# A change to a kernel

A Trainium2 kernel in Tile. Each change is traced through the code before it is run; then its result is given, and at the end why.

## The inputs

From the reference program:

~~~python
D_MODEL = 1024
BATCH = 1
SEQ = 1024
DEPTH = 1
N_MIXERS = 2
N_FNET_LAYERS = (DEPTH + N_MIXERS - 1) // N_MIXERS
N_SSD_LAYERS = DEPTH // N_MIXERS
LN_EPS = 1e-5
DEEPNORM_ALPHA = (2.0 * DEPTH) ** 0.25
DEEPNORM_BETA = (8.0 * DEPTH) ** -0.25
FN_WIDTH = D_MODEL
FN_GROUPS = 8
FN_GROUP_DIM = FN_WIDTH // FN_GROUPS
SSM_EXPAND = 2
D_INNER = SSM_EXPAND * D_MODEL
HEAD_DIM = 64
N_SSM_HEADS = D_INNER // HEAD_DIM
SSM_GROUPS = 8
HEADS_PER_GROUP = N_SSM_HEADS // SSM_GROUPS
D_STATE = 128
SSM_CONV = 5
CHUNK = 128
CONV_DIM = D_INNER + 2 * SSM_GROUPS * D_STATE
D_IN_PROJ = D_INNER + CONV_DIM + 2 * N_SSM_HEADS
D_FF = 2816
FF_CONV = 3
kernel_name = "bidir_fnet_ssd_hybrid_deepnorm"
~~~

The reference program's inputs, by name, type and shape:

~~~text
x: float32 [1, 1024, 1024]
emb_ln_g: float32 [1024]
emb_ln_b: float32 [1024]
fn_w_in: float32 [1, 1024, 1024]
fn_b_in: float32 [1, 1024]
fn_w_out: float32 [1, 1024, 1024]
fn_b_out: float32 [1, 1024]
ssd_w_in: float32 [0, 1024, 6208]
ssd_conv_w: float32 [0, 5, 4096]
ssd_conv_b: float32 [0, 4096]
ssd_a_log_fwd: float32 [0, 32]
ssd_a_log_bwd: float32 [0, 32]
ssd_dt_bias_fwd: float32 [0, 32]
ssd_dt_bias_bwd: float32 [0, 32]
ssd_d: float32 [0, 32]
ssd_norm_g: float32 [0, 2048]
ssd_w_out: float32 [0, 2048, 1024]
ln_tok_g: float32 [1, 1024]
ln_tok_b: float32 [1, 1024]
ff_w_up: float32 [1, 1024, 5632]
ff_conv_w: float32 [1, 3, 5632]
ff_conv_b: float32 [1, 5632]
ff_w_down: float32 [1, 2816, 1024]
ln_ffn_g: float32 [1, 1024]
ln_ffn_b: float32 [1, 1024]
~~~

## The kernel

This version passes the check below. Parts that the changes do not touch are left out, as marked.

~~~python
import math
from contextlib import ExitStack
import numpy as np
import concourse.bass as bass
import concourse.tile as tile
from concourse import mybir
from concourse._compat import with_exitstack
F32 = mybir.dt.float32
F32R = mybir.dt.float32r
AF = mybir.ActivationFunctionType
ALU = mybir.AluOpType
P = 128
SEQ = 1024
D = 1024
KT = D // P
G = 8
GD = 128
DFF = 2816
NF = DFF // P
HALF = 512
NFREQ = 514
EPS = 1e-5
ALPHA = 2.0 ** 0.25
def parts(v):
    w = np.ascontiguousarray(v, np.float64).astype(np.float32)
    u = w.view(np.uint32).astype(np.uint64)
    u = (u + 0x7FF + ((u >> 12) & 1)) & 0xFFFFF000
    hi = u.astype(np.uint32).view(np.float32)
    return hi, (np.asarray(v, np.float64) - hi).astype(np.float32)
def constants():
    j = np.arange(1, 64)
    d = np.arange(GD)
    s = 1.0 / math.sqrt(GD)
    ang = 2.0 * np.pi * ((d[:, None] * j[None, :]) % GD) / GD
    ctab = np.concatenate(
        [np.cos(ang), np.ones((GD, 1)), np.where(d % 2 == 0, 1.0, -1.0)[:, None], np.sin(ang)], axis=1
    ) * s
    n = np.arange(HALF)
    k = np.arange(HALF + 1)
    a2 = 2.0 * np.pi * ((n[:, None] * k[None, :]) % SEQ) / SEQ
    cc = np.zeros((HALF, NFREQ))
    cc[:, : HALF + 1] = np.cos(a2) / 32.0
    ss = np.sin(a2[:, :HALF]) / 32.0
    ss[:, 0] = 0.0
    ss[0] = 0.0
    alt = np.zeros((P, NFREQ))
    alt[0, : HALF + 1] = np.where(k % 2 == 0, -1.0, 1.0) / 32.0
    for r in (32, 64, 96):
        alt[r] = alt[0]
    dlt = np.zeros((40, 2))
    dlt[:8, 0] = 32.0
    dlt[32:40, 0] = 32.0
    msk = np.zeros((8, 520))
    for g in range(8):
        msk[g, 2 * g : 2 * g + 2] = 1.0
        msk[g, 16 + 63 * g : 16 + 63 * (g + 1)] = 1.0
    m0 = np.ones((P, 1))
    m0[0] = 0.0
    small = np.concatenate([ctab, np.eye(P), m0, np.full((P, 2), -0.5)], axis=1)
    f = np.float32
    return {
        "c_small": small.astype(f),
        "c_cos": np.stack([v.reshape(4, P, NFREQ) for v in parts(cc)], axis=2),
        "c_sin": np.stack([v.reshape(4, P, HALF) for v in parts(ss)], axis=2),
        "c_alt": alt.astype(f),
        "c_dlt": dlt.astype(f),
        "c_msk": msk.astype(f),
    }
def row_order():
    t = np.arange(HALF)
    r = (SEQ - t) % SEQ
    r[0] = HALF
    return np.concatenate([t, r])
def layout(inp):
    a = {}
    a["x"] = inp["x"][0][row_order()].reshape(8, P, D)
    a["winT"] = inp["fn_w_in"][0].T.reshape(G, GD, D)
    wo = inp["fn_w_out"][0].reshape(G, GD, D)
    a["w1"] = wo[:, 1:64].reshape(4, 126, D)
    a["w2"] = wo[:, :64:-1].reshape(4, 126, D)
    e = wo[:, 0:65:64].reshape(16, D)
    we = np.zeros((80, D), e.dtype)
    for r in (0, 32, 64):
        we[r : r + 16] = e
    a["we"] = we
    up = inp["ff_w_up"][0].reshape(2, KT // 2, P, 2, NF, P)
    a["wup"] = up.transpose(4, 3, 2, 0, 1, 5).reshape(NF, 2, P, D)
    a["wd"] = inp["ff_w_down"][0].reshape(NF, P, D)
    cw = np.concatenate([inp["ff_conv_w"][0], inp["ff_conv_b"][0][None]], axis=0).reshape(4, 2, NF, P)
    a["cols"] = np.concatenate(
        [
            inp["emb_ln_g"].reshape(KT, P).T,
            inp["fn_b_in"][0].reshape(G, P).T,
            inp["ln_tok_g"][0].reshape(KT, P).T,
            inp["ln_tok_b"][0].reshape(KT, P).T,
            cw.transpose(3, 2, 1, 0).reshape(P, NF * 8),
        ],
        axis=1,
    )
    a["rows"] = np.stack(
        [
            inp["emb_ln_g"],
            inp["emb_ln_b"],
            inp["fn_b_out"][0],
            inp["ln_tok_g"][0],
            inp["ln_tok_b"][0],
            inp["ln_ffn_g"][0],
            inp["ln_ffn_b"][0],
        ]
    ).reshape(7, 1, D)
    a.update(constants())
    return {k: np.ascontiguousarray(v) for k, v in a.items()}
@with_exitstack
def encoder_layer(ctx: ExitStack, tc: tile.TileContext, a, out: bass.AP):
    nc = tc.nc
    cpool = ctx.enter_context(tc.tile_pool(name="cpool", bufs=1))
    pool = ctx.enter_context(tc.tile_pool(name="pool", bufs=1))
    ps = ctx.enter_context(tc.tile_pool(name="ps", bufs=8, space=bass.MemoryType.PSUM))
    dram = ctx.enter_context(tc.tile_pool(name="dram", bufs=1, space=bass.MemoryType.DRAM))
    N4, N2 = 46, 7
    def t4(shape, dt, name):
        return pool.tile(shape, dt, name=name, tag="t4", bufs=N4)
    def t2(shape, dt, name):
        return pool.tile(shape, dt, name=name, tag="t2", bufs=N2)
    def st(shape, dt, name):
        return pool.tile(shape, dt, name=name, tag="small", bufs=24)
    def bank(name):
        return ps.tile([P, 512], F32, name=name, tag="bank")
    def raw(ap):
        return ap.bitcast(F32)
    def flat(ap):
        return ap.rearrange("p a b -> p (a b)")
    def lows(lo, src, hi, eng=nc.vector):
        eng.tensor_tensor(out=lo, in0=src, in1=raw(hi), op=ALU.subtract)
    def split(hi, lo, src, eng=nc.vector):
        nc.scalar.copy(out=hi, in_=src)
        lows(lo, src, hi, eng)
    def mm3(outs, lh, ll, rh, rl, first, last, **kw):
        n = len(outs)
        for i in range(n):
            nc.tensor.matmul(outs[i], ll, rh[i], start=first, stop=False, **kw)
        for i in range(n):
            nc.tensor.matmul(outs[i], lh, rl[i], start=False, stop=False, **kw)
        for i in range(n):
            nc.tensor.matmul(outs[i], lh, rh[i], start=False, stop=last, **kw)
    hs = (slice(0, 512), slice(512, 1024))
    small = cpool.tile([P, 2 * P + 3], F32, name="small")
    nc.sync.dma_start(out=small, in_=a["c_small"])
    dft = small[:, 0:P]
    ident = small[:, P : 2 * P]
    m0 = small[:, 2 * P : 2 * P + 1]
    mhalf = small[:, 2 * P + 1 : 2 * P + 3]
    cols = cpool.tile([P, 32 + NF * 8], F32, name="cols")
    nc.sync.dma_start(out=cols, in_=a["cols"])
    def row(i, name):
        t = t4([P, D], F32, name)
        nc.sync.dma_start(out=t, in_=a["rows"][i].broadcast_to([P, D]))
        return t
    def stats(x, name, out):
        bs = st([P, 2, 6], F32, name + "bs")
        for h in range(2):
            nc.vector.bn_stats(out=bs[:, h], in_=x[:, hs[h]])
        nc.vector.bn_aggr(out=out, in_=bs)
    def rstd(mv, name):
        n = mv.shape[1]
        v = st([P, n], F32, name + "v")
        rs = st([P, n], F32, name + "rs")
        nc.vector.tensor_scalar(out=v, in0=mv[:, :, 1], scalar1=EPS, scalar2=None, op0=ALU.add)
        nc.gpsimd.tensor_tensor(out=rs, in0=v, in1=mhalf[:, 0:n], op=ALU.pow)
        return rs
    def center(x, mv, rs, q):
        nc.vector.tensor_scalar(
            out=x, in0=x, scalar1=mv[:, q, 0:1], scalar2=rs[:, q : q + 1], op0=ALU.subtract, op1=ALU.mult
        )
    xt = [None] * 8
    def load_x(i):
        xt[i] = t4([P, D], F32, f"x{i}")
        nc.sync.dma_start(out=xt[i], in_=a["x"][i])
    winT = []
    def load_win(g):
        t = t4([P, D], F32, f"winT{g}")
        nc.sync.dma_start(out=t, in_=a["winT"][g])
        winT.append(t)
# ... lines 184 to 196 left out
    hT = [None] * 4
    gT = [None] * 4
    mvs = [None] * 8
    def pair_stats(t):
        mv = st([P, 2, 2], F32, f"mv{t}")
        for q in range(2):
            stats(xt[t + 4 * q], f"x{t}{q}", mv[:, q])
        mvs[t] = mv, rstd(mv, f"x{t}")
    def pair_center(t):
        f, r = xt[t], xt[4 + t]
        center(f, *mvs[t], 0)
        center(r, *mvs[t], 1)
        e = t4([P, D], F32, f"e{t}")
        o = t4([P, D], F32, f"o{t}")
        if t == 0:
            nc.vector.scalar_tensor_tensor(out=e, in0=r, scalar=m0, in1=f, op0=ALU.mult, op1=ALU.add)
            nc.vector.scalar_tensor_tensor(out=o, in0=f, scalar=m0, in1=r, op0=ALU.mult, op1=ALU.subtract)
        else:
            nc.vector.tensor_tensor(out=e, in0=f, in1=r, op=ALU.add)
            nc.gpsimd.tensor_tensor(out=o, in0=f, in1=r, op=ALU.subtract)
        eo[t] = (e, o)
        hT[t] = [[t4([P, KT, P], F32R, f"hT{t}{z}{l}") for l in range(2)] for z in range(2)]
    def turn(t, z):
        for q in range(2):
            b = bank(f"tr{t}{z}{q}")
            for i in range(4):
                c0 = (q * 4 + i) * P
                nc.tensor.transpose(out=b[:, i * P : (i + 1) * P], in_=eo[t][z][:, c0 : c0 + P], identity=ident)
            k = slice(4 * q, 4 * q + 4)
            split(flat(hT[t][z][0][:, k]), flat(hT[t][z][1][:, k]), b)
    def residual(t):
        for i in (t, 4 + t):
            nc.vector.tensor_tensor(out=xt[i], in0=xt[i], in1=embg, op=ALU.mult)
            nc.gpsimd.tensor_tensor(out=xt[i], in0=xt[i], in1=bout, op=ALU.add)
    wph = [t4([P, D], F32R, f"wph{kt}") for kt in range(KT)]
    wpl = [t4([P, D], F32R, f"wpl{kt}") for kt in range(KT)]
    wps = {}
    def project(kt, g):
        if g % 4 == 0:
            wps[kt] = bank(f"wps{g}{kt}")
        q = g % 4
        nc.tensor.matmul(
            wps[kt][:, q * P : (q + 1) * P], winT[g][:, kt * P : (kt + 1) * P], dft, start=True, stop=True
        )
    def project_done(kt, half, via_pool):
        b, c, sc = wps[kt], hs[half], cols[:, kt : kt + 1]
        nc.scalar.activation(out=wph[kt][:, c], in_=b, func=AF.Identity, scale=sc)
        if via_pool:
            v = t2([P, 512], F32, f"wpv{kt}")
            nc.scalar.activation(out=v, in_=b, func=AF.Identity, scale=sc)
            nc.gpsimd.tensor_tensor(out=wpl[kt][:, c], in0=v, in1=raw(wph[kt][:, c]), op=ALU.subtract)
        else:
            nc.vector.scalar_tensor_tensor(
                out=wpl[kt][:, c], in0=b, scalar=sc, in1=raw(wph[kt][:, c]), op0=ALU.mult, op1=ALU.subtract
            )
    def groups_of(w):
        return w.rearrange("p (g c) -> p g c", c=P)
    def spread(dst, src, q):
        m = slice(16 + 252 * q, 16 + 252 * (q + 1))
        e = slice(8 * q, 8 * q + 8)
        return (
            (dst[:, m].rearrange("p (g c) -> p g c", c=63), src[:, :, 0:63]),
            (dst[:, e].rearrange("p (g c) -> p g c", c=2), src[:, :, 63:65]),
        )
    def even_part(b):
        return b[:, 0:264].rearrange("p (g c) -> p g c", c=66)
    def mix_even(t):
        g = [t4([P, 2, 520], F32R, f"ge{t}"), t4([P, 2, 504], F32R, f"go{t}")]
        gT[t] = g
        be = [bank(f"be{t}{q}") for q in range(2)]
        he, hl = hT[t][0]
        for kt in range(KT):
            mm3(
                [even_part(x) for x in be],
                he[:, kt],
                hl[:, kt],
                [groups_of(wph[kt])[:, 4 * q : 4 * q + 4, 0:66] for q in range(2)],
                [groups_of(wpl[kt])[:, 4 * q : 4 * q + 4, 0:66] for q in range(2)],
                kt == 0,
                kt == KT - 1,
            )
        def done():
            for q in range(2):
                src = even_part(be[q])
                for hi, sr in spread(g[0][:, 0], src, q):
                    nc.scalar.copy(out=hi, in_=sr)
                for (hi, sr), (lo, _) in zip(spread(g[0][:, 0], src, q), spread(g[0][:, 1], src, q)):
                    lows(lo, sr, hi)
        return done
    def mix_odd(t):
        g = gT[t][1]
        bo = bank(f"bo{t}")
        ho, hl = hT[t][1]
        b3 = bo.rearrange("p (g c) -> p g c", c=64)
        for kt in range(KT):
            mm3(
                [b3],
                ho[:, kt],
                hl[:, kt],
                [groups_of(wph[kt])[:, :, 64:128]],
                [groups_of(wpl[kt])[:, :, 64:128]],
                kt == 0,
                kt == KT - 1,
            )
        def done():
            g3 = [g[:, l].rearrange("p (g c) -> p g c", c=63) for l in range(2)]
            split(g3[0], g3[1], b3[:, :, 1:64])
        return done
    hx = t2([P, KT, 65], F32R, "hx")
    ex = t2([P, 520], F32R, "ex")
    nc.gpsimd.memset(raw(hx), 0.0)
    nc.gpsimd.memset(raw(ex), 0.0)
    def mid_row():
        bx = [bank(f"bx{q}") for q in range(2)]
        for kt in range(KT):
            for l, w in enumerate((wph[kt], wpl[kt])):
                for q in range(2):
                    nc.tensor.matmul(
                        even_part(bx[q])[0:65],
                        hx[:, kt],
                        groups_of(w)[:, 4 * q : 4 * q + 4, 0:66],
                        start=kt == 0 and l == 0,
                        stop=kt == KT - 1 and l == 1,
                    )
        return bx
    def mid_done(bx):
        for r0 in (0, 64):
            for q in range(2):
                src = even_part(bx[q])[r0 : r0 + 1]
                for (hi, sr), (lo, _) in zip(
                    spread(ex[r0 : r0 + 1], src, q), spread(ex[r0 + 32 : r0 + 33], src, q)
                ):
                    split(hi, lo, sr)
    bT = cpool.tile([P, G], F32, name="bT")
    def bias_mul(g):
        nc.gpsimd.tensor_tensor(out=winT[g], in0=winT[g], in1=embb, op=ALU.mult)
    def bias_sum(g):
        nc.scalar.activation(out=winT[g], in_=winT[g], func=AF.Identity, accum_out=bT[:, g : g + 1])
    b8 = t2([40, 520], F32R, "b8")
    def bias_block():
# ... lines 337 to 339 left out
        bs8 = t2([8, P], F32, "bs8")
        nc.scalar.copy(out=bs8, in_=bb[:8, :P])
        msk = t2([8, 520], F32, "msk")
        nc.sync.dma_start(out=msk, in_=a["c_msk"])
        nc.gpsimd.memset(raw(b8), 0.0)
        b8f = t2([8, 520], F32, "b8f")
        for w0, cw, s0 in ((0, 2, 63), (16, 63, 0)):
            m = slice(w0, w0 + 8 * cw)
            nc.vector.tensor_tensor(
                out=b8f[:, m].rearrange("p (g c) -> p g c", c=cw),
                in0=msk[:, m].rearrange("p (g c) -> p g c", c=cw),
                in1=bs8[:, s0 : s0 + cw].unsqueeze(1).broadcast_to([8, 8, cw]),
                op=ALU.mult,
            )
        nc.scalar.copy(out=b8[0:8], in_=b8f)
        lows(b8[32:40], b8f, b8[0:8])
    def table(name, src, n):
        tiles = []
        for t in range(4):
            tt = t4([P, 2, n], F32R, f"{name}{t}")
            nc.gpsimd.dma_start(out=tt, in_=src[t])
            tiles.append(tt)
        return tiles
    for g in range(4):
        for kt in range(KT):
            project(kt, g)
    pair_stats(0)
    for kt in range(KT):
# ... lines 368 to 376 left out
    for kt in range(4):
        project_done(kt, 1, False)
    turn(0, 1)
    for kt in range(4, 8):
        for g in range(4, 8):
            project(kt, g)
        project_done(kt, 1, False)
    for g in range(2):
        bias_mul(g)
    pair_center(1)
    for l in range(2):
        nc.scalar.copy(out=hx[:, :, 64 * l : 64 * l + 1], in_=raw(hT[0][1][l][:, :, 0:1]))
    for t in range(4):
        de = mix_even(t)
        if t < 2:
            pair_stats(t + 2)
            for g in range(4 * t + 2, min(4 * t + 6, 8)):
                bias_mul(g)
        if t < 3:
            turn(t + 1, 0)
        de()
        if t < 2:
            pair_center(t + 2)
        do = mix_odd(t)
        if t < 3:
            turn(t + 1, 1)
        do()
        if t < 2:
            for g in range(4 * t, 4 * t + 4):
                bias_sum(g)
        if t == 0:
            embg = row(0, "embg")
            bout = row(2, "bout")
        if t == 1:
            alt = t2([P, NFREQ], F32R, "alt")
            nc.gpsimd.dma_start(out=alt, in_=a["c_alt"])
            dlt = cpool.tile([40, 2], F32R, name="dlt")
            nc.gpsimd.dma_start(out=dlt, in_=a["c_dlt"])
            ctab = table("ct", a["c_cos"], NFREQ)
            nc.scalar.mul(embg, embg, ALPHA)
            nc.vector.scalar_tensor_tensor(out=bout, in0=embb, scalar=ALPHA, in1=bout, op0=ALU.mult, op1=ALU.add)
        if t == 2:
            bx0 = mid_row()
            bias_block()
            mid_done(bx0)
            pte = t2([80, NFREQ], F32R, "pte")
            nc.gpsimd.memset(raw(pte), 0.0)
        if t in (1, 2):
            residual(t - 1)
    wee_f = t4([80, D], F32, "wee_f")
    nc.sync.dma_start(out=wee_f, in_=a["we"])
    wee = t4([80, D], F32R, "wee")
    folds, we, wo = [], [], []
    def fold_load(j):
        ta = t4([126, D], F32, f"w1_{j}")
        tb = t4([126, D], F32, f"w2_{j}")
        nc.sync.dma_start(out=ta, in_=a["w1"][j])
        nc.sync.dma_start(out=tb, in_=a["w2"][j])
        folds.append((ta, tb, t4([126, D], F32, f"wd_{j}")))
    def fold_sums(j):
        ta, tb, td = folds[j]
        nc.vector.tensor_tensor(out=td, in0=ta, in1=tb, op=ALU.subtract)
        nc.gpsimd.tensor_tensor(out=ta, in0=ta, in1=tb, op=ALU.add)
    def fold_split(j, lst, src):
        w = [t4([126, D], F32R, f"wf{len(we)}{len(wo)}{l}") for l in range(2)]
        split(w[0], w[1], src)
        lst.append(w)
    blocks = [slice(0, 128)] + [slice(16 + 126 * j, 142 + 126 * j) for j in range(4)]
    cs = (slice(0, 258), slice(258, 514))
    pt, qt = [], []
    def dft_cos(bi):
        sl = blocks[bi]
        m = sl.stop - sl.start
        bp = [bank(f"bp{bi}{q}") for q in range(2)]
        o2 = [bp[0][:m, 0:258], bp[1][:m, 0:256]]
        for t in range(4):
            ge = gT[t][0]
            mm3(
                o2,
                ge[:, 0, sl],
                ge[:, 1, sl],
                [ctab[t][:, 0, c] for c in cs],
                [ctab[t][:, 1, c] for c in cs],
                t == 0,
                False,
            )
        nc.tensor.matmul(bp[0][:m, 0:2], b8[:, sl], dlt, start=False, stop=False)
        for q in range(2):
            nc.tensor.matmul(o2[q], ex[:, sl], alt[:, cs[q]], start=False, stop=True)
        if bi == 0:
            w = pte
            for q in range(2):
                s16 = o2[q][0:16]
                nc.scalar.copy(out=w[0:16, cs[q]], in_=s16)
                lows(w[32:48, cs[q]], s16, w[0:16, cs[q]])
                nc.scalar.copy(out=w[64:80, cs[q]], in_=s16)
        else:
            w = t4([126, 2, NFREQ], F32R, f"pt{bi}")
            for q in range(2):
                split(w[:, 0, cs[q]], w[:, 1, cs[q]], o2[q])
        pt.append(w)
    def dft_sin(j):
        sl = slice(126 * j, 126 * (j + 1))
        bq = bank(f"bq{j}")
        for t in range(4):
            g = gT[t][1]
            mm3([bq[:126]], g[:, 0, sl], g[:, 1, sl], [stab[t][:, 0]], [stab[t][:, 1]], t == 0, t == 3)
        w = t4([126, 2, HALF], F32R, f"qt{j}")
        split(w[:, 0], w[:, 1], bq[:126])
        qt.append(w)
    for j in range(4):
        fold_load(j)
    stab = table("sn", a["c_sin"], HALF)
    for bi in range(5):
        dft_cos(bi)
        if bi == 0:
            nc.scalar.copy(out=wee, in_=wee_f)
        if bi < 4:
            fold_sums(bi)
        if bi:
            fold_split(bi - 1, wo, folds[bi - 1][2])
        if bi == 1:
            nc.vector.tensor_tensor(out=wee[64:80], in0=wee_f[64:80], in1=raw(wee[64:80]), op=ALU.subtract)
    q5 = t2([126, 5, 65], F32R, "q5")
    nc.gpsimd.memset(raw(q5), 0.0)
    for j in range(4):
        for l in range(2):
            nc.scalar.copy(out=q5[:, j, 64 * l : 64 * l + 1], in_=raw(pt[j + 1][:, l, HALF : HALF + 1]))
    nc.scalar.copy(out=q5[0:80, 4, 0:1], in_=raw(pt[0][:, HALF : HALF + 1]))
    for j in range(4):
        dft_sin(j)
        fold_split(j, we, folds[j][0])
        if j < 2:
            residual(j + 2)
    h1d = dram.tile([8, P, D], F32, name="h1d")
    vt = [[[t4([P, 2, 512], F32, f"v{q}{k2}{s}") for s in range(2)] for k2 in range(2)] for q in range(2)]
    def mid_out():
        b5 = [bank(f"b5{h}") for h in range(2)]
        for j in range(4):
            for l in range(2):
                for h in range(2):
                    nc.tensor.matmul(b5[h][0:65], q5[:, j], we[j][l][:, hs[h]], start=j == 0 and l == 0, stop=False)
        for h in range(2):
            nc.tensor.matmul(b5[h][0:65], q5[0:80, 4], wee[:, hs[h]], start=False, stop=True)
            z = xt[4][0:1, hs[h]]
            for r0 in (0, 64):
                nc.vector.tensor_tensor(out=z, in0=b5[h][r0 : r0 + 1], in1=z, op=ALU.add)
    def out_sin(t):
        kc = slice(t * P, (t + 1) * P)
        bv = [bank(f"bv{t}{h}") for h in range(2)]
        for j in range(4):
            mm3(
                bv,
                qt[j][:, 0, kc],
                qt[j][:, 1, kc],
                [wo[j][0][:, c] for c in hs],
                [wo[j][1][:, c] for c in hs],
                j == 0,
                j == 3,
            )
        for h in range(2):
            q = t2([P, 512], F32, f"q{t}{h}")
            nc.scalar.copy(out=q, in_=bv[h])
            f, r = xt[t][:, hs[h]], xt[4 + t][:, hs[h]]
            nc.gpsimd.tensor_tensor(out=f, in0=f, in1=q, op=ALU.subtract)
            nc.gpsimd.tensor_tensor(out=r, in0=r, in1=q, op=ALU.add)
    bws = {}
    def out_cos(t, part):
        kc = slice(t * P, (t + 1) * P)
        if part == 0:
            bws[t] = [bank(f"bw{t}{h}") for h in range(2)]
            for h in range(2):
                nc.tensor.matmul(bws[t][h], pt[0][:, kc], wee[:, hs[h]], start=True, stop=False)
        for j in (0, 1) if part == 0 else (2, 3):
            mm3(
                bws[t],
                pt[j + 1][:, 0, kc],
                pt[j + 1][:, 1, kc],
                [we[j][0][:, c] for c in hs],
                [we[j][1][:, c] for c in hs],
                False,
                j == 3,
            )
    def out_ln(t):
        mv = [st([P, 1, 2], F32, f"zmv{t}{q}") for q in range(2)]
        ids = (t, 4 + t)
        def adds(q):
            for h in range(2):
                z = xt[ids[q]][:, hs[h]]
                if ids[q] == 4:
                    nc.vector.scalar_tensor_tensor(out=z, in0=bws[t][h], scalar=m0, in1=z, op0=ALU.mult, op1=ALU.add)
                else:
                    nc.vector.tensor_tensor(out=z, in0=z, in1=bws[t][h], op=ALU.add)
        def finish(q, rs):
            center(xt[ids[q]], mv[q], rs, 0)
            nc.sync.dma_start(out=h1d[ids[q]], in_=xt[ids[q]])
        adds(0)
        stats(xt[ids[0]], f"z{t}0", mv[0][:, 0])
        rs0 = rstd(mv[0], f"z{t}0")
        adds(1)
        finish(0, rs0)
        stats(xt[ids[1]], f"z{t}1", mv[1][:, 0])
        finish(1, rstd(mv[1], f"z{t}1"))
    def out_turn(t, s, both=False):
        c = slice(t * P, (t + 1) * P)
        for q in range(2):
            b = bank(f"tt{t}{s}{q}")
            for u in range(4):
                c0 = (q * 4 + u) * P
                nc.tensor.transpose(
                    out=b[:, u * P : (u + 1) * P], in_=xt[4 * s + t][:, c0 : c0 + P], identity=ident
                )
            for u in range(4):
                k = 4 * q + u
                dst = vt[q][u // 2][s][:, u % 2, c]
                src = b[:, u * P : (u + 1) * P]
                g, be = cols[:, 16 + k : 17 + k], cols[:, 24 + k : 25 + k]
                if both and q == 1:
                    nc.vector.tensor_scalar(out=dst, in0=src, scalar1=g, scalar2=be, op0=ALU.mult, op1=ALU.add)
                else:
                    nc.scalar.activation(out=dst, in_=src, func=AF.Identity, scale=g, bias=be)
    raws, sums, ast, bst = {}, {}, {}, {}
    def load_up(j):
        raws[j] = []
        for v in range(2):
            w = t4([P, D], F32, f"wr{j}{v}")
            nc.sync.dma_start(out=w, in_=a["wup"][j, v])
            raws[j].append(w)
    def sub(o, x, y):
        nc.gpsimd.tensor_tensor(out=o, in0=x, in1=y, op=ALU.subtract)
# ... lines 607 to 622 left out
    def prep(j, which):
        for i in which:
            t = t4([P, 2, 4, P], F32R, f"a{i}_{j}")
            split(flat(t[:, 0]), flat(t[:, 1]), sums[j][i])
            ast[j, i] = t
    v11, v12 = [[vt[0][k2][s] for k2 in range(2)] for s in range(2)]
    v21, v22 = [[vt[1][k2][s] for k2 in range(2)] for s in range(2)]
    ca, cb = slice(0, 256), slice(256, 512)
    full = slice(0, 512)
    s1v, s2v, s4v = [], [], []
    bsrc = {1: v11, 2: v21, 3: v22, 4: s4v, 5: s1v, 6: s2v, 7: v12}
    def prep_b(i, c, eng=nc.vector):
        if i not in bst:
            bst[i] = [[t4([P, 2, 512], F32R, f"b{i}{k2}{l}") for l in range(2)] for k2 in range(2)]
        for k2 in range(2):
            hi, lo = bst[i][k2]
            split(hi[:, :, c], lo[:, :, c], bsrc[i][k2][:, :, c], eng)
    def bsums(t, eng, n=1):
        c = slice(t * P, (t + n) * P)
        if t == 0:
            s1v.extend(t4([P, 2, 512], F32, f"s1v{k2}") for k2 in range(2))
            s2v.extend(t4([P, 2, 512], F32, f"s2v{k2}") for k2 in range(2))
        for k2 in range(2):
            for o, x, y in ((s1v, v12, v11), (s2v, v22, s1v), (v12, v22, v12)):
                eng.tensor_tensor(out=o[k2][:, :, c], in0=x[k2][:, :, c], in1=y[k2][:, :, c], op=ALU.subtract)
    def prod(j, i, b, first, last, c=full):
        t = ast[j, i]
        for kt in range(4):
            rh, rl = bst[i][kt // 2]
            mm3(
                [b[:, c]],
                t[:, 0, kt],
                t[:, 1, kt],
                [rh[:, kt % 2, c]],
                [rl[:, kt % 2, c]],
                first and kt == 0,
                last and kt == 3,
                skip_group_check=not first,
            )
    bx, by, bz, cc = {}, {}, {}, {}
    def add(o, b, x):
        nc.vector.tensor_tensor(out=o, in0=b, in1=x, op=ALU.add)
    def first_two(j):
        if j > 1:
            bx[j] = bank(f"bx{j}")
            prod(j, 1, bx[j], True, True)
            cc[j] = [t4([P, SEQ], F32, f"c{j}{v}") for v in range(2)]
            nc.scalar.copy(out=cc[j][0][:, 0:512], in_=bx[j])
        by[j] = bank(f"by{j}")
        prod(j, 6, by[j], True, True)
    def u2(j):
        c = cc[j][0]
        add(c[:, 512:], by[j], c[:, 0:512])
    load_up(0)
    out_sin(0)
    prep_sums(0)
    mid_out()
    out_cos(0, 0)
    out_cos(0, 1)
    out_ln(0)
    for t in range(1, 4):
        out_sin(t)
        out_cos(t, 0)
        if t == 3:
            prep(0, (1, 2))
            prep_b(1, ca)
            prep_b(2, ca)
            prep_b(5, ca)
            prep(0, (5, 6))
        for s in range(2):
            out_turn(t - 1, s)
        out_cos(t, 1)
        out_ln(t)
        if t < 3:
            bsums(t - 1, nc.vector)
    load_up(1)
    bx[0], by[0], bz[0], bx[1] = [bank(n) for n in ("bx0", "by0", "bz0", "bx1")]
    cc[0] = [t4([P, SEQ], F32, f"c0{v}") for v in range(2)]
    prod(0, 1, bx[0], True, True, ca)
    nc.scalar.copy(out=cc[0][0][:, ca], in_=bx[0][:, ca])
    prod(0, 5, bz[0], True, True, ca)
    prod(0, 2, bx[0], False, True, ca)
    prep_b(6, ca, nc.gpsimd)
    prep_sums(1)
    out_turn(3, 0, True)
    prep_b(1, cb)
    prep_b(2, cb, nc.gpsimd)
    prep(1, (1,))
    prod(0, 6, by[0], True, True, ca)
    out_turn(3, 1, True)
    bsums(2, nc.vector, 2)
    prod(0, 1, bx[0], False, True, cb)
    nc.scalar.copy(out=cc[0][0][:, cb], in_=bx[0][:, cb])
    prep_b(5, cb)
    prep_b(6, cb)
    prod(0, 2, bx[0], False, True, cb)
    prod(1, 1, bx[1], True, True)
    cc[1] = [t4([P, SEQ], F32, f"c1{v}") for v in range(2)]
    prep(1, (2,))
    prep(0, (7,))
    prep_b(7, full)
    nc.scalar.copy(out=cc[1][0][:, 0:512], in_=bx[1])
    prod(0, 5, bz[0], False, True, cb)
    prod(0, 6, by[0], False, True, cb)
    prod(1, 2, bx[1], False, True)
    u2(0)
    for k2 in range(2):
# ... lines 730 to 736 left out
    gd = dram.tile([NF, P, SEQ], F32, name="gd")
    def tap(t, c, w, lo, hi, sh, wi):
        nc.vector.scalar_tensor_tensor(
            out=t[:, lo:hi],
            in0=c[:, lo + sh : hi + sh],
            scalar=w[:, wi : wi + 1],
            in1=t[:, lo:hi],
            op0=ALU.mult,
            op1=ALU.add,
        )
    spill, ct = {}, {}
    def store(j):
        nc.scalar.dma_start(out=gd[j], in_=spill.pop(j))
# ... lines 750 to 762 left out
    def conv_done(j):
        tg, tv = ct.pop((j, 0)), ct.pop((j, 1))
        nc.scalar.activation(out=tg, in_=tg, func=AF.Silu)
        nc.gpsimd.tensor_tensor(out=tg, in0=tg, in1=tv, op=ALU.mult)
        spill[j] = tg
    groups = [range(0, 3), range(3, 6)] + [range(k, k + 4) for k in range(6, NF, 4)]
    down_in = {}
    def load_down_raw(k):
        gr = t4([P, SEQ], F32, f"gr{k}")
        nc.sync.dma_start(out=gr, in_=gd[k])
        wr = t4([P, D], F32, f"wdr{k}")
        nc.sync.dma_start(out=wr, in_=a["wd"][k])
        return gr, wr
    def load_down_g(k):
        gr, wr = down_in[k] = down_in.get(k) or load_down_raw(k)
        g = [t4([P, SEQ], F32R, f"g{k}{l}") for l in range(2)]
        split(g[0], g[1], gr)
        return g
    def load_down_w(k):
        wr = down_in.pop(k)[1]
        w = [t4([P, D], F32R, f"wd{k}{l}") for l in range(2)]
        split(w[0], w[1], wr)
        return w
    def load_down(k):
        return load_down_g(k), load_down_w(k)
    acc = []
    def load_acc(i):
        z = t4([P, D], F32, f"acc{i}")
        nc.sync.dma_start(out=z, in_=h1d[i])
        acc.append(z)
    def residual2(i):
        for eng, c in ((nc.vector, slice(0, 384)), (nc.gpsimd, slice(384, 1024))):
            eng.tensor_tensor(out=acc[i][:, c], in0=acc[i][:, c], in1=tokg[:, c], op=ALU.mult)
            eng.tensor_tensor(out=acc[i][:, c], in0=acc[i][:, c], in1=tokb[:, c], op=ALU.add)
    for j in range(NF):
        if j + 2 < NF:
# ... lines 799 to 827 left out
        nc.scalar.copy(out=cg[:, 0:512], in_=bx[j])
# ... lines 829 to 850 left out
    fin = {}
    def down_mm(b, rc, hh, ks, first, last, cs=hs):
        for q, (g, w) in enumerate(ks):
            mm3(
                [b[h][:, 0 : cs[h].stop - cs[h].start] for h in hh],
                g[0][:, rc],
                g[1][:, rc],
                [w[0][:, cs[h]] for h in hh],
                [w[1][:, cs[h]] for h in hh],
                first and q == 0,
                last and q == len(ks) - 1,
            )
    def finish(i):
        mv, rs = fin.pop(i)
        rc = slice(i * P, (i + 1) * P)
        z = acc[i]
        n = 512 if i < 7 else 768
        c, d = slice(0, n), slice(n, 1024)
        nb = st([P, 1], F32, f"nb{i}")
        nc.vector.scalar_tensor_tensor(
            out=z[:, c], in0=z[:, c], scalar=mv[:, 0, 0:1], in1=ffg[:, c], op0=ALU.subtract, op1=ALU.mult
        )
        nc.vector.scalar_tensor_tensor(
            out=nb, in0=mv[:, 0, 0:1], scalar=-1.0, in1=rs, op0=ALU.mult, op1=ALU.mult
        )
        nc.scalar.activation(out=z[:, d], in_=z[:, d], func=AF.Identity, scale=rs, bias=nb)
        nc.vector.scalar_tensor_tensor(
            out=z[:, c], in0=z[:, c], scalar=rs, in1=ffb[:, c], op0=ALU.mult, op1=ALU.add
        )
        nc.gpsimd.tensor_tensor(out=z[:, d], in0=z[:, d], in1=ffg[:, d], op=ALU.mult)
        nc.gpsimd.tensor_tensor(out=z[:, d], in0=z[:, d], in1=ffb[:, d], op=ALU.add)
        if i < 7:
            nc.sync.dma_start(out=out[rc], in_=z)
        else:
            for e in (c, d):
                nc.sync.dma_start(out=out[rc, e], in_=z[:, e])
# ... lines 887 to 933 left out
def kernel(**inputs):
# ... lines 935 to 939 left out
    for name, v in arrays.items():
        aps[name] = nc.dram_tensor(name, v.shape, mybir.dt.from_np(v.dtype), kind="ExternalInput").ap()
    out = nc.dram_tensor("out", (SEQ, D), F32, kind="ExternalOutput").ap()
# ... lines 943 to 951 left out
~~~

## The check

Each version is built for the chip and then run in the instruction-level simulator with its race detector on. The run must end, and the outputs must be finite and agree with the reference within bounds. A version can fail by a data race, a semaphore race, a deadlock, NaN or inf, wrong values, a read of memory that it has not written, or a refusal by the build. The simulator fills memory that was never written with NaN and refuses most reads of bytes that still belong to an earlier tile. Tile gives a tile its slot at its first write; tiles of one tag take their slots in the order in which the code first writes them, while other ready work may be reordered; a deadlock over slots is found when the kernel is built. The race detector takes semaphore waits and drains, with what follows from them, as order. Queue order serves between TensorE's matmuls and transposes, except in the row-tile case below; on another engine it does not order a compute instruction's write after an earlier compute instruction's read, whatever the distance. It also counts as data races, when nothing orders them, two engines on one PSUM bank and 32-partition quadrant, reads included; two matmuls from different row tiles of one tiling mode into one bank and quadrant; and two Pool instructions in which different Q7 cores both read or both write the same 16 partitions, the cores being counted from each operand's start partition. A wait on an engine's compute instruction covers its earlier compute instructions. Most reads of SBUF or PSUM bytes last written under another tensor's name are refused, padding included.

## Change 1, to the kernel above

~~~diff
--- before.py
+++ after.py
@@ -35,18 +35,20 @@
     ctab = np.concatenate(
         [np.cos(ang), np.ones((GD, 1)), np.where(d % 2 == 0, 1.0, -1.0)[:, None], np.sin(ang)], axis=1
     ) * s
-    n = np.arange(HALF)
-    k = np.arange(HALF + 1)
-    a2 = 2.0 * np.pi * ((n[:, None] * k[None, :]) % SEQ) / SEQ
-    cc = np.zeros((HALF, NFREQ))
-    cc[:, : HALF + 1] = np.cos(a2) / 32.0
-    ss = np.sin(a2[:, :HALF]) / 32.0
-    ss[:, 0] = 0.0
-    ss[0] = 0.0
-    alt = np.zeros((P, NFREQ))
-    alt[0, : HALF + 1] = np.where(k % 2 == 0, -1.0, 1.0) / 32.0
-    for r in (32, 64, 96):
-        alt[r] = alt[0]
+    nv = row_order()[:HALF]
+    ke, ko = np.append(nv[:256], HALF), nv[256:]
+    cc = np.zeros((2, P, NFREQ))
+    ss = np.zeros((2, P, HALF))
+    for u in range(2):
+        n = nv[256 * u : 256 * u + P, None]
+        cc[u, :, :257] = np.cos(2.0 * np.pi * (n * ke % SEQ) / SEQ) / 32.0
+        cc[u, :, 258:] = np.cos(2.0 * np.pi * (n * ko % SEQ) / SEQ) / 32.0
+        ss[u] = np.sin(2.0 * np.pi * (n * nv % SEQ) / SEQ) / 32.0
+    ss[0, 0, :256] = 0.0
+    ss[0, 0, 256:] = np.where(ko % 4 == 1, 1.0, -1.0) / 32.0
+    alt = np.zeros((P, 258))
+    for r in (0, 32, 64, 96):
+        alt[r, :257] = np.where(ke % 4 == 0, 1.0, -1.0) / 32.0
     dlt = np.zeros((40, 2))
     dlt[:8, 0] = 32.0
     dlt[32:40, 0] = 32.0
@@ -60,14 +62,16 @@
     f = np.float32
     return {
         "c_small": small.astype(f),
-        "c_cos": np.stack([v.reshape(4, P, NFREQ) for v in parts(cc)], axis=2),
-        "c_sin": np.stack([v.reshape(4, P, HALF) for v in parts(ss)], axis=2),
+        "c_cos": np.stack(parts(cc), axis=2),
+        "c_sin": np.stack(parts(ss), axis=2),
         "c_alt": alt.astype(f),
         "c_dlt": dlt.astype(f),
         "c_msk": msk.astype(f),
     }
 def row_order():
-    t = np.arange(HALF)
+    i = np.arange(0, 256, 2)
+    t = np.concatenate([i, HALF - i, i + 1, HALF - 1 - i])
+    t[P] = 256
     r = (SEQ - t) % SEQ
     r[0] = HALF
     return np.concatenate([t, r])
@@ -260,9 +264,8 @@
         )
     def even_part(b):
         return b[:, 0:264].rearrange("p (g c) -> p g c", c=66)
+    half_a = {}
     def mix_even(t):
-        g = [t4([P, 2, 520], F32R, f"ge{t}"), t4([P, 2, 504], F32R, f"go{t}")]
-        gT[t] = g
         be = [bank(f"be{t}{q}") for q in range(2)]
         he, hl = hT[t][0]
         for kt in range(KT):
@@ -276,15 +279,23 @@
                 kt == KT - 1,
             )
         def done():
-            for q in range(2):
-                src = even_part(be[q])
-                for hi, sr in spread(g[0][:, 0], src, q):
-                    nc.scalar.copy(out=hi, in_=sr)
-                for (hi, sr), (lo, _) in zip(spread(g[0][:, 0], src, q), spread(g[0][:, 1], src, q)):
-                    lows(lo, sr, hi)
+            if t % 2 == 0:
+                half_a[0] = va = t2([P, 520], F32, f"va{t}")
+                for q in range(2):
+                    for d, s in spread(va, even_part(be[q]), q):
+                        nc.scalar.copy(out=d, in_=s)
+                return
+            va = half_a[0]
+            v = t4([P, 2, 520], F32, f"ve{t}")
+            gT[t // 2] = [t4([P, 2, 520], F32R, f"ge{t}{i}") for i in range(2)], []
+            for i, op in ((0, ALU.add), (1, ALU.subtract)):
+                for q in range(2):
+                    for (d, s), (x, _) in zip(spread(v[:, i], even_part(be[q]), q), spread(va, even_part(be[q]), q)):
+                        nc.vector.tensor_tensor(out=d, in0=x, in1=s, op=op)
+                g = gT[t // 2][0][i]
+                split(g[:, 0], g[:, 1], v[:, i])
         return done
     def mix_odd(t):
-        g = gT[t][1]
         bo = bank(f"bo{t}")
         ho, hl = hT[t][1]
         b3 = bo.rearrange("p (g c) -> p g c", c=64)
@@ -299,8 +310,25 @@
                 kt == KT - 1,
             )
         def done():
-            g3 = [g[:, l].rearrange("p (g c) -> p g c", c=63) for l in range(2)]
-            split(g3[0], g3[1], b3[:, :, 1:64])
+            src = b3[:, :, 1:64]
+            if t % 2 == 0:
+                half_a[1] = t2([P, G, 63], F32, f"vb{t}")
+                nc.scalar.copy(out=half_a[1], in_=src)
+                return
+            vb = half_a[1]
+            v = t4([P, 2, G, 63], F32, f"vo{t}")
+            for i in range(2):
+                g = t4([P, 2, 504], F32R, f"go{t}{i}")
+                gT[t // 2][1].append(g)
+                if i == 0:
+                    nc.vector.tensor_tensor(out=v[:, i], in0=vb, in1=src, op=ALU.subtract)
+                elif t == 1:
+                    nc.vector.scalar_tensor_tensor(
+                        out=v[:, i], in0=vb, scalar=m0, in1=src, op0=ALU.mult, op1=ALU.add
+                    )
+                else:
+                    nc.vector.tensor_tensor(out=v[:, i], in0=vb, in1=src, op=ALU.add)
+                split(g[:, 0], g[:, 1], flat(v[:, i]))
         return done
     hx = t2([P, KT, 65], F32R, "hx")
     ex = t2([P, 520], F32R, "ex")
@@ -355,7 +383,7 @@
         lows(b8[32:40], b8f, b8[0:8])
     def table(name, src, n):
         tiles = []
-        for t in range(4):
+        for t in range(2):
             tt = t4([P, 2, n], F32R, f"{name}{t}")
             nc.gpsimd.dma_start(out=tt, in_=src[t])
             tiles.append(tt)
@@ -384,8 +412,6 @@
     for g in range(2):
         bias_mul(g)
     pair_center(1)
-    for l in range(2):
-        nc.scalar.copy(out=hx[:, :, 64 * l : 64 * l + 1], in_=raw(hT[0][1][l][:, :, 0:1]))
     for t in range(4):
         de = mix_even(t)
         if t < 2:
@@ -394,6 +420,11 @@
                 bias_mul(g)
         if t < 3:
             turn(t + 1, 0)
+        if t == 0:
+            for l in range(2):
+                c0 = hT[1][0][l][:, :, 0:1]
+                nc.scalar.copy(out=hx[:, :, 64 * l : 64 * l + 1], in_=raw(c0))
+                nc.scalar.mul(c0, raw(hT[0][1][l][:, :, 0:1]), -1.0)
         de()
         if t < 2:
             pair_center(t + 2)
@@ -408,7 +439,7 @@
             embg = row(0, "embg")
             bout = row(2, "bout")
         if t == 1:
-            alt = t2([P, NFREQ], F32R, "alt")
+            alt = t2([P, 258], F32R, "alt")
             nc.gpsimd.dma_start(out=alt, in_=a["c_alt"])
             dlt = cpool.tile([40, 2], F32R, name="dlt")
             nc.gpsimd.dma_start(out=dlt, in_=a["c_dlt"])
@@ -449,20 +480,21 @@
         m = sl.stop - sl.start
         bp = [bank(f"bp{bi}{q}") for q in range(2)]
         o2 = [bp[0][:m, 0:258], bp[1][:m, 0:256]]
-        for t in range(4):
-            ge = gT[t][0]
-            mm3(
-                o2,
-                ge[:, 0, sl],
-                ge[:, 1, sl],
-                [ctab[t][:, 0, c] for c in cs],
-                [ctab[t][:, 1, c] for c in cs],
-                t == 0,
-                False,
-            )
-        nc.tensor.matmul(bp[0][:m, 0:2], b8[:, sl], dlt, start=False, stop=False)
         for q in range(2):
-            nc.tensor.matmul(o2[q], ex[:, sl], alt[:, cs[q]], start=False, stop=True)
+            for u in range(2):
+                ge = gT[u][0][q]
+                mm3(
+                    [o2[q]],
+                    ge[:, 0, sl],
+                    ge[:, 1, sl],
+                    [ctab[u][:, 0, cs[q]]],
+                    [ctab[u][:, 1, cs[q]]],
+                    u == 0,
+                    q == 1 and u == 1,
+                )
+            if q == 0:
+                nc.tensor.matmul(bp[0][:m, 0:2], b8[:, sl], dlt, start=False, stop=False)
+                nc.tensor.matmul(o2[q], ex[:, sl], alt, start=False, stop=True)
         if bi == 0:
             w = pte
             for q in range(2):
@@ -478,9 +510,19 @@
     def dft_sin(j):
         sl = slice(126 * j, 126 * (j + 1))
         bq = bank(f"bq{j}")
-        for t in range(4):
-            g = gT[t][1]
-            mm3([bq[:126]], g[:, 0, sl], g[:, 1, sl], [stab[t][:, 0]], [stab[t][:, 1]], t == 0, t == 3)
+        for i, c in enumerate((slice(0, 256), slice(256, 512))):
+            for u in range(2):
+                g = gT[u][1][i]
+                mm3(
+                    [bq[:126, c]],
+                    g[:, 0, sl],
+                    g[:, 1, sl],
+                    [stab[u][:, 0, c]],
+                    [stab[u][:, 1, c]],
+                    i == 0 and u == 0,
+                    i == 1 and u == 1,
+                    skip_group_check=i == 1,
+                )
         w = t4([126, 2, HALF], F32R, f"qt{j}")
         split(w[:, 0], w[:, 1], bq[:126])
         qt.append(w)
@@ -501,8 +543,8 @@
     nc.gpsimd.memset(raw(q5), 0.0)
     for j in range(4):
         for l in range(2):
-            nc.scalar.copy(out=q5[:, j, 64 * l : 64 * l + 1], in_=raw(pt[j + 1][:, l, HALF : HALF + 1]))
-    nc.scalar.copy(out=q5[0:80, 4, 0:1], in_=raw(pt[0][:, HALF : HALF + 1]))
+            nc.scalar.copy(out=q5[:, j, 64 * l : 64 * l + 1], in_=raw(pt[j + 1][:, l, 256:257]))
+    nc.scalar.copy(out=q5[0:80, 4, 0:1], in_=raw(pt[0][:, 256:257]))
     for j in range(4):
         dft_sin(j)
         fold_split(j, we, folds[j][0])
@@ -542,7 +584,8 @@
             nc.gpsimd.tensor_tensor(out=r, in0=r, in1=q, op=ALU.add)
     bws = {}
     def out_cos(t, part):
-        kc = slice(t * P, (t + 1) * P)
+        k0 = t * P + 2 * (t // 2)
+        kc = slice(k0, k0 + P)
         if part == 0:
             bws[t] = [bank(f"bw{t}{h}") for h in range(2)]
             for h in range(2):
~~~

### Trace

1. The diff, in order.
 - `constants`: `c_cos` [2,128,2,514], `c_sin` [2,128,2,512], `c_alt` [128,258]. Frequencies are now ordered by `nv = row_order()[:HALF]`, even ones first.
 - `row_order`: the first 512 entries become evens, mirrored evens, odds, mirrored odds.
 - `mix_even`/`mix_odd`: tiles `va`, `vb` (t2), `ve`, `vo`, `ge`, `go` (t4). Tile pairs are combined by sum and difference.
 - `table`: two tiles instead of four.
 - `hx` copy moved to t == 0, after `turn(1, 0)`; column 0 of `hT[1][0]` is overwritten.
 - `alt` narrowed; `dft_cos`, `dft_sin` split by parity; `q5` takes column 256; `out_cos` skips the pad columns.
 - No hunk touches `out_turn`, `prod`, `tap`, the convolution or the down projection.

2. Row order by hand. `i` = 0,2,…,254. Tile 0 is 0,2,…,254. Tile 1 is 512,510,…,258 with its first entry set to 256. Tile 2 is 1,3,…,255; tile 3 is 511,509,…,257. Mirror tiles 4 to 7 hold 1024 minus these, except that tile 4 row 0 is sequence row 512. All 1024 rows occur once.

3. Does the cosine folding hold? cos at 512−n equals (−1)^k times cos at n. `va + s` serves even k and `va - s` odd k, matching `i` 0 and 1. Row 0 needs x0 ± x512, while tile 1 row 0 first holds e256. The line `nc.scalar.copy(out=hx…, in_=raw(c0))` saves e256, then `nc.scalar.mul(c0, raw(hT[0][1][l][:, :, 0:1]), -1.0)` writes x512, because `o` row 0 is −x512. For even k the e256 term needs cos(πk/2), which `np.where(ke % 4 == 0, 1.0, -1.0)` gives. For odd k it is zero, and no `alt` matmul is issued for q = 1. This closes.

4. Does the sine folding hold? sin at 512−n is −(−1)^k times sin at n: subtract for even k, add for odd k. For u = 0, i = 1, `scalar=m0` removes −x512 from row 0 and leaves o256, multiplied by ±1/32 by k mod 4. For i = 0, row 0 meets `ss[0, 0, :256] = 0.0`. The junk there is finite. This closes.

5. Frequency columns. `ke` has 257 entries, column 257 is zero, and odd k starts at 258. `out_cos` takes starts 0, 128, 258, 386, ending at 514. k = 512 is column 256, as `q5` now reads. k = 0 stays in column 0 for `dlt`. Frequency row order equals `nv`, so the residual in `xt[t]` matches the DFT output row for row.

6. PSUM groups in `dft_sin`. The first matmul clears the bits of the whole bank over its quadrants. Columns 256:512 then begin with start False on clear bits, so they overwrite; the Trainium skill's PSUM page gives this idiom for disjoint columns. Columns 0:256 receive no stop. On hardware that page says the last flag has no observable effect; the group bookkeeping is not printed, so no failure is established here.

7. Operand legality. Each new `tensor_tensor` and `scalar_tensor_tensor` has one PSUM tensor (`s` or `src`) and one SBUF tensor (`va` or `vb`), both starting at partition 0; `m0` is in SBUF. `spread` fills columns 0:16 and 16:520 of `va` and of each `v[:, i]`, so `split` reads nothing unwritten.

8. Slots of t2, N2 = 7. At t = 2, after `mid_row` releases `hx`, the live tiles are `ex`, `alt`, `va2`, `vb2`, `bs8`, `msk`, `b8`: seven. `b8f` is an eighth. Does this lock? `va2` and `vb2` are released by the `done` functions of t = 3. Those read `hT[3]`, `wph`, new banks and t4 tiles, none of which depends on `b8f`. In code order no other new t4 tile is printed between, and bank use is two for `bx0`, the one behind `bb`, and then `be3`, below eight. Other ready work may be moved ahead, so t = 3 can free two slots and `b8f` then gets one. The three left-out lines of `bias_block` cannot be checked. It closes on the printed lines, with some risk.

9. Slots of t4, N4 = 46. At t = 1, around `vo1`: 8 `xt`, 16 `wp`, 4 `winT`, 3 rows, 2 even sums, 2 odd `hT[1]`, 4 `hT[2]`, 2 e/o of tile 3, `vo1` and two `go`, about 44. The tables then need two slots rather than four. No slot grows: 2·520·4 = 4160 bytes was already the maximum. This fits.

10. Who uses sequence order after the mixer? `out_turn` writes `vt[q][u // 2][s][:, u % 2, c]` with `c = slice(t * P, (t + 1) * P)`: columns are the rows of `xt[4 * s + t]` in order. The products keep that column order into `cc[j]`. The depthwise convolution has FF_CONV = 3 taps over the sequence and is built from `tap`, which multiplies the slice `c[:, lo + sh : hi + sh]`, a contiguous run at a fixed shift.

11. Is that tap pattern still right? Previously columns 0..511 were positions 0..511, and columns 513..1023 were 1023 down to 513, so the neighbours of a position lay one column away (apart from edges). Now column 1 holds position 2; its neighbours 1 and 3 lie in columns 256 and 257, while columns 0 and 2 hold positions 0 and 4. A shift of one column mixes positions two apart. For tile 2, column 256 holds position 1, with neighbours 0 and 2 in columns 0 and 1.

12. Could something restore the order? `out_turn`, `h1d`, `store` to `gd[j]`, `load_down_raw` and `down_mm` with `rc` all carry the same column order, and no hunk alters them. `conv_taps` is left out, but it is unchanged and passed with consecutive positions. The same fixed column slices cannot give the right neighbours for both orders. A row permutation at the output could only move results, not repair a SiLU gate fed by the wrong neighbours.

13. Weighing. The DFT algebra, operands and t4 slots close. The t2 pressure in step 8 and the missing stop in step 6 are possible troubles with no failure established. The convolution fault needs no special schedule: two of three taps read wrong rows for nearly every position, giving finite but wrong feed-forward output. The forecast is that the kernel builds, runs to the end and fails the comparison with wrong values.

Verdict before the run: it gives wrong values (chance of passing: 3 in 100).

### Result

The version deadlocked.

~~~text
DeadlockException: Deadlock detected!
Tile b8f_797 (needed by I-798, InstTensorTensor from kernel.py::376) is waiting for a slot of tag 't2' of pool 'pool' (bufs=7); all of that tag's slots are held by alt_631, b8_127, bs8_792, ex_123, msk_794, va2_709, vb2_753.
If the tiles on a line above must be live at the same time, raise bufs= for their tag or give some of them another tag.
  line 986, in kernel: with tile.TileContext(nc) as tc:
~~~

## Trying a fix

The message says b8f_797 wants an eighth t2 slot while alt, b8, bs8, ex, msk, va2 and vb2 hold seven. Step 8 counted these, but wrongly let t = 3 run ahead: the change's `va` and `vb` tiles, written at t = 2, are read only in code after `bias_block`. `b8f` must therefore take no slot; `msk`, dead after the product, can hold it, without more memory. Hidden behind this is the fault of steps 10 to 13: `tap` needs position-ordered columns, while the new `row_order` reaches them. Only `x` needs folding; tiles 1 and 3 must be reversed back and rows interleaved before `h1d` and `vt`, in tile order 0, 2, 1, 3, because `ca` now needs tiles 0 and 2. Step 6's missing stop is mended too.

~~~diff
--- before.py
+++ after.py
@@ -36,5 +36,5 @@
         [np.cos(ang), np.ones((GD, 1)), np.where(d % 2 == 0, 1.0, -1.0)[:, None], np.sin(ang)], axis=1
     ) * s
-    nv = row_order()[:HALF]
+    nv = row_order(True)[:HALF]
     ke, ko = np.append(nv[:256], HALF), nv[256:]
     cc = np.zeros((2, P, NFREQ))
@@ -68,9 +68,12 @@
         "c_dlt": dlt.astype(f),
         "c_msk": msk.astype(f),
+        "c_rev": np.eye(P)[:, -np.arange(P) % P].astype(f),
     }
-def row_order():
-    i = np.arange(0, 256, 2)
-    t = np.concatenate([i, HALF - i, i + 1, HALF - 1 - i])
-    t[P] = 256
+def row_order(fold=False):
+    t = np.arange(HALF)
+    if fold:
+        i = np.arange(0, 256, 2)
+        t = np.concatenate([i, HALF - i, i + 1, HALF - 1 - i])
+        t[P] = 256
     r = (SEQ - t) % SEQ
     r[0] = HALF
@@ -78,5 +81,5 @@
 def layout(inp):
     a = {}
-    a["x"] = inp["x"][0][row_order()].reshape(8, P, D)
+    a["x"] = inp["x"][0][row_order(True)].reshape(8, P, D)
     a["winT"] = inp["fn_w_in"][0].T.reshape(G, GD, D)
     wo = inp["fn_w_out"][0].reshape(G, GD, D)
@@ -371,5 +374,5 @@
         nc.sync.dma_start(out=msk, in_=a["c_msk"])
         nc.gpsimd.memset(raw(b8), 0.0)
-        b8f = t2([8, 520], F32, "b8f")
+        b8f = msk
         for w0, cw, s0 in ((0, 2, 63), (16, 63, 0)):
             m = slice(w0, w0 + 8 * cw)
@@ -521,5 +524,5 @@
                     [stab[u][:, 1, c]],
                     i == 0 and u == 0,
-                    i == 1 and u == 1,
+                    u == 1,
                     skip_group_check=i == 1,
                 )
@@ -612,6 +615,15 @@
                     nc.vector.tensor_tensor(out=z, in0=z, in1=bws[t][h], op=ALU.add)
         def finish(q, rs):
-            center(xt[ids[q]], mv[q], rs, 0)
-            nc.sync.dma_start(out=h1d[ids[q]], in_=xt[ids[q]])
+            z = xt[ids[q]]
+            center(z, mv[q], rs, 0)
+            if t % 2:
+                rev = small[:, t // 2 : t // 2 + P]
+                for h in range(2):
+                    b = bank(f"rv{t}{q}{h}")
+                    nc.tensor.matmul(b, rev, z[:, hs[h]], start=True, stop=True)
+                    nc.scalar.copy(out=z[:, hs[h]], in_=b)
+            for h in range(2):
+                rows = h1d[4 * q + 2 * (t % 2) + h].rearrange("(r e) d -> r e d", e=2)
+                nc.sync.dma_start(out=rows[:, t // 2], in_=z[64 * h : 64 * h + 64])
         adds(0)
         stats(xt[ids[0]], f"z{t}0", mv[0][:, 0])
@@ -622,5 +634,5 @@
         finish(1, rstd(mv[1], f"z{t}1"))
     def out_turn(t, s, both=False):
-        c = slice(t * P, (t + 1) * P)
+        c = slice((t % 2) * P, (t % 2 + 1) * P)
         for q in range(2):
             b = bank(f"tt{t}{s}{q}")
@@ -632,5 +644,5 @@
             for u in range(4):
                 k = 4 * q + u
-                dst = vt[q][u // 2][s][:, u % 2, c]
+                dst = vt[q][u // 2][s][:, u % 2].rearrange("p (r e) -> p r e", e=2)[:, c, t // 2]
                 src = b[:, u * P : (u + 1) * P]
                 g, be = cols[:, 16 + k : 17 + k], cols[:, 24 + k : 25 + k]
@@ -717,4 +729,5 @@
         c = cc[j][0]
         add(c[:, 512:], by[j], c[:, 0:512])
+    nc.sync.dma_start(out=dft, in_=a["c_rev"])
     load_up(0)
     out_sin(0)
@@ -724,5 +737,5 @@
     out_cos(0, 1)
     out_ln(0)
-    for t in range(1, 4):
+    for prev, t in ((0, 2), (2, 1), (1, 3)):
         out_sin(t)
         out_cos(t, 0)
@@ -734,9 +747,9 @@
             prep(0, (5, 6))
         for s in range(2):
-            out_turn(t - 1, s)
+            out_turn(prev, s)
         out_cos(t, 1)
         out_ln(t)
-        if t < 3:
-            bsums(t - 1, nc.vector)
+        if t == 1:
+            bsums(0, nc.vector, 2)
     load_up(1)
     bx[0], by[0], bz[0], bx[1] = [bank(n) for n in ("bx0", "by0", "bz0", "bx1")]
~~~

With `b8f` in `msk`, seven t2 slots suffice. `c_rev` reuses the dead `dft` columns; with the first column of `ident` beside them it reverses tiles 1 and 3, so `vt`, `h1d` and the output keep the old order, and no tile grows. Risks are the left-out end of `kernel`, which likely restores rows through `row_order()`, two more banks per reversed tile, and a slot wait after t = 2 that the first deadlock hid. Passing is more likely than not. Chance of passing: 66 in 100.

The patched version passed the check.

The run confirms that the patched version builds and agrees with the reference; it was not run on a chip. It bears out the guess that left-out lines restore rows in the old order; that they call `row_order()` for it is not shown. "must therefore take no slot" is too strong: another tag could hold `va` and `vb`. "Only `x` needs folding" is false: `nv` calls `row_order(True)` too. The patch cures, but leaves t2 no spare slot there; the `dft_sin` stop, untested alone, is not proven.

## Why change 1 failed

The rule, from the message: tiles of one tag that must be live together have to fit its `bufs`. Before the change the `done` functions wrote straight into `t4` tiles, so they held no slot of the `t2` tag, and the count here, with `b8f`, was six.

The second fault's rule, from `tap`: a shift of one column has to be a step of one position. The old `row_order` kept it, edges apart.

On a chip. The build stops while the instructions are being ordered, so no program exists and nothing reaches a chip.

The trace in hindsight. Step 8 counted eight tiles for seven slots, then closed the count with "Other ready work may be moved ahead, so t = 3 can free two slots". Permission to reorder was taken as a guarantee. The step checked data, banks and `t4` tiles, but not that the releasing readers and the blocked writer are both `nc.vector` instructions, with the readers later in code; likely they stayed behind it. Step 13 then ranked this as only possible and forecast, falsely, that the kernel builds and runs to the end.

Step 9 stands: its list adds up to 44 of 46, with the two `ge1` tiles, which live until `dft_cos`, as its "2 even sums".

The convolution argument of steps 10 to 12 is sound on the printed lines, though the calls of `tap` are left out, but it was not run: the build stopped first, and the patched version mends both faults at once.

To carry over. When a change adds tiles to a shared tag, count that tag at every first write while they are live. If the count exceeds `bufs`, do not close it on readers that come later in the code unless it is shown that they run before the blocked write, least of all on the blocked writer's own engine.
